# A change to a kernel

A Trainium2 kernel in raw Bass. Each change is traced through the code before it is run; then its result is given, and at the end why.

## The inputs

From the reference program:

~~~python
D_MODEL = 1024
BATCH = 1
SEQ = 512
DEPTH = 2
HEAD_DIM = 64
BLOCK = 128
A_Q_HEADS = 8
A_KV_HEADS = 2
A_WINDOW = 128
B_Q_HEADS = 8
B_KV_HEADS = 2
CMP_LEN = 32
CMP_STRIDE = 16
CMP_HIDDEN = 128
SLC_LEN = 64
N_SLC = 16
N_LOCAL_SLC = 2
B_WINDOW = 512
D_FF = 2816
CONV_WIDTH = 3
ROPE_THETA = 10000.0
EPS = 1e-6
TINY = 1e-30
A_WIDTH = A_Q_HEADS * HEAD_DIM
A_KV_WIDTH = A_KV_HEADS * HEAD_DIM
B_WIDTH = B_Q_HEADS * HEAD_DIM
B_KV_WIDTH = B_KV_HEADS * HEAD_DIM
N_NSA_GATES = 3 * B_Q_HEADS
IN_SIZES = (A_WIDTH, A_KV_WIDTH, A_KV_WIDTH,
            B_WIDTH, B_KV_WIDTH, B_KV_WIDTH, B_KV_WIDTH, B_KV_WIDTH, B_KV_WIDTH, B_KV_WIDTH,
            N_NSA_GATES, D_MODEL, D_MODEL)
IN_COLS = sum(IN_SIZES)
N_A_LAYERS = DEPTH // 2
N_B_LAYERS = DEPTH - N_A_LAYERS
DN_HEADS = 8
DN_HEAD_DIM = D_MODEL // DN_HEADS
DN_WIDTH = DN_HEADS * DN_HEAD_DIM
CONV_K = 4
DN_CHUNK = 64
DA_HEADS = 8
DA_HEAD_DIM = D_MODEL // (2 * DA_HEADS)
DA_V_DIM = 2 * DA_HEAD_DIM
Q_BLOCK = 128
def setup_inputs(seed=0):
    out = dict(first_inputs(seed))
    for name, value in second_inputs(seed + 1).items():
        if name != "x":
            out[name + "_2"] = value
    return out
def setup_inputs(seed=0):
    import zlib
    import numpy as np
    out = dict(_drawn_inputs(seed))
    spreads = {}
    factors = {'cmp_b1': 3.075,
     'ffn_conv_b': 3.242,
     'a_norm_w_2': 6.255,
     'b_lambda_2': 7.12,
     'b_subln_w_2': 6.424}
    for name, (base, spread) in spreads.items():
        noise = np.random.default_rng([zlib.crc32(name.encode()), seed]).standard_normal(out[name].shape)
        drawn = base * np.exp(spread * noise) if base else spread * noise
        out[name] = __import__('jax').numpy.asarray(drawn.astype(out[name].dtype))
    for name, factor in factors.items():
        out[name] = (out[name] * factor).astype(out[name].dtype)
    return out
~~~

## The kernel

This version passes the check below. Parts that the changes do not touch are left out, as marked.

~~~python
from contextlib import ExitStack, contextmanager
import math
import numpy as np
import concourse.bass as bass
from concourse import mybir
F32 = mybir.dt.float32
I32 = mybir.dt.int32
U32 = mybir.dt.uint32
F32R = mybir.dt.float32r
ALU = mybir.AluOpType
ACT = mybir.ActivationFunctionType
AX = mybir.AxisListType.X
P = 128
T = 512
NT = T // P
D = 1024
KD = D // P
LAYERS = 2
HD = 64
R = 8
HIGHS = 2
FF = 2816
PAIRS = FF // P
NC = 31
# ... lines 25 to 30 left out
QA, KA, QB, KS, KW, KC, VC, NFM = 0, 4, 5, 9, 10, 11, 12, 13
GATE_C, TM_COLS = 384, 408
S_LAYER = [13, 16, 4, 8, 8, 8, 2 * PAIRS, PAIRS]
LAYER_SLOTS = -(-sum(S_LAYER) // R) * R
LAYER_PAD = LAYER_SLOTS - sum(S_LAYER)
# ... lines 36 to 42 stand in the diff
for _n, _w in (("gains", 32), ("sinks", 8), ("conv", 4 * 2 * PAIRS), ("b1", 2), ("pos", 64),
               ("w2k", 256), ("w2v", 256)):
    SM[_n] = (_o, _o + _w)
    _o += _w
SM_COLS = _o
# ... lines 48 to 62 left out
class Book:
    def __init__(self):
        self.marks, self.per, self.count = {}, {}, {}
class Sequence:
    def __init__(self, eng, settled, old, new, *channels):
# ... lines 68 to 87 stand in the diff
            if not per:
# ... lines 89 to 96 stand in the diff
            moving = more if moving is None else moving + more
        assert total > 0, (ch, n)
        return total if moving is None else moving + total
    def at(self, mark, of=None, back=None, first=False):
        counts = self.old.marks.get(mark)
# ... lines 102 to 118 stand in the diff
                moving = v * (16 * per // R) if moving is None else moving + v * (16 * per // R)
        return n % R, value if moving is None else moving + value
    @contextmanager
    def loop(self, name, count):
        start = dict(self.n)
        self.eng.sem_inc(self.settled, 1)
        with self.eng.Fori(0, count) as v:
            self.loops.append((name, v))
            yield v
            self.loops.pop()
        self.new.count[name] = count
        for ch, n in self.n.items():
            per = n - start.get(ch, 0)
            self.new.per[(ch, name)] = per
            self.n[ch] = start.get(ch, 0) + per * count
# ... lines 134 to 152 stand in the diff
        def sb(name, shape, dt=F32):
            return ctx.enter_context(nc.sbuf_tensor(name, shape, dt))
        def semaphore(name):
            return ctx.enter_context(nc.semaphore(name))
        pe_done, act_done, dve_done, pool_done = (semaphore(n) for n in ("pe_done", "act_done", "dve_done", "pool_done"))
        slot_used = semaphore("slot_used")
        weights_cast, weights_split = semaphore("weights_cast"), semaphore("weights_split")
        settled = semaphore("settled")
        const_in, positions_in, x_in, small_in, ids_in, result_out = (
            semaphore(n) for n in ("const_in", "positions_in", "x_in", "small_in", "ids_in", "result_out"))
        numbers_placed, table_read = semaphore("numbers_placed"), semaphore("table_read")
        table_filled, rows_gathered, rows_scattered, rows_written, rows_back = (
# ... lines 165 to 170 stand in the diff
            return const[:, CC[name][0]:CC[name][1]]
        ident, ones, perm = cc("ident"), cc("ones"), cc("perm")
        small = sb("small", [P, max(SM_COLS, S2_COLS)])
        ids = sb("ids", [P, 8], I32)
        scratch = sb("scratch", [P, 4, 8], I32)
# ... lines 176 to 182 left out
        ring = sb("ring", [P, R, D])
# ... lines 184 to 189 left out
        def rounded(name, part):
            tiles, cols = part.shape[1:]
            twin = nc.alloc_sbuf_tensor_at(name, [P, tiles * cols], F32R, offset=arena_start + 4 * part.offset)
            return twin.rearrange("p (a c) -> p a c", a=tiles)
        used = [0]
        def take(*dims):
            n = int(np.prod(dims))
            start = used[0]
            used[0] += -(-n // 8) * 8
            assert used[0] <= ARENA, used[0]
            part = arena[:, start:start + n]
            if len(dims) > 1:
                letters = "abcd"[:len(dims)]
                part = part.rearrange(f"p ({' '.join(letters)}) -> p {' '.join(letters)}",
                                      **dict(zip(letters, dims)))
            return part
# ... lines 206 to 241 left out
        used[0] = 0
# ... lines 243 to 250 left out
        BETA, G, GC, EKD, EL, NBE = range(6)
        sc = take(6, 32)
# ... lines 253 to 261 left out
        used[0] = 0
# ... lines 263 to 273 left out
        rs3 = take(T)
        lam = take(160)
# ... lines 276 to 283 stand in the diff
        rc = take(24, NT)
        idx = take(JOBS)
# ... lines 286 to 302 stand in the diff
        yd = {m: nc.dram_tensor(f"rows_out_{m}", (2 * T, D), F32, kind="Internal").ap() for m in ("m0", "m1")}
        wstream = ins["wstream"]
# ... lines 305 to 313 left out
        UNITS = units()
# ... lines 315 to 319 left out
        def _(sp):
            seq = Sequence(sp, settled, old, new, "dma_const", "dma_pos", "dma_x", "dma_out", "dma_small")
# ... lines 322 to 328 stand in the diff
                sp.dma_start(ring[:, r, :], wstream[r]).then_inc(slot_in[r], 16)
            sp.dma_start(ids[:], ins["ids"]).then_inc(ids_in, seq.step("ids", ch="dma_ids", inc=16))
            for i, m in enumerate(("m0", "m1")):
                sp.dma_start(tab[m].rearrange("(p n) o -> p (n o)", p=P), ins["oob"]) \
                    .then_inc(table_filled[i], seq.step(f"{m}.table", ch=f"dma_tab{i}", inc=16))
# ... lines 334 to 367 stand in the diff
            sp.wait_ge(act_done, seq.at("layer_end.begin.act", first=True))
            sp.wait_ge(dve_done, seq.at("layer_end.begin.dve", first=True))
            sp.dma_start(small[:, 0:SM_COLS], ins["small"][1]).then_inc(small_in, seq.step(ch="dma_small", inc=16))
            fill(per_layer + 1, 2 * per_layer)
            sp.wait_ge(pe_done, seq.at("layer_end.begin.pe"))
            sp.wait_ge(slot_used, seq.at("layer_end.begin.pe", of="slot"))
            sp.wait_ge(act_done, seq.at("layer_end.begin.act"))
# ... lines 375 to 390 stand in the diff
        @blk.gpsimd
        def _(pool):
            seq = Sequence(pool, settled, old, new, "pool", "dma_t", "dma_i", "dma_g0", "dma_g1", "dma_y0", "dma_y1", "split", "stream_pool")
            seq.step(ch="stream_pool", inc=R)
            pool.sem_inc(pool_done, seq.step(inc=16))
            for i in range(2):
                pool.dma_start(scratch[:, i, :], ins["ids"]).then_inc(rows_gathered[i], seq.step(ch=f"dma_g{i}", inc=16))
# ... lines 398 to 401 left out
            def split(n):
                for _ in range(n):
                    c = seq.n["stream_pool"]
                    w = ring[:, c % R, :]
                    pool.wait_ge(weights_cast, seq.following("split"))
                    pool.tensor_tensor(ring_r[:, c % R, :], w, highs[:, c % HIGHS, :].bitcast(F32), ALU.subtract) \
                        .then_inc(weights_split, seq.step(ch="split"))
                    seq.step(ch="stream_pool")
# ... lines 410 to 423 left out
            def at(table):
                return bass.IndirectOffsetOnAxis(ap=table, axis=0)
            for m in ("m0", "m1"):
# ... lines 427 to 437 left out
                pool.dma_start(idx.bitcast(I32), tab[m].rearrange("(p n) o -> p (n o)", p=P)) \
                    .then_inc(table_read, seq.step(ch="dma_i", inc=16))
                pool.wait_ge(table_read, seq.so_far("dma_i"))
                pool.wait_ge(pool_done, seq.so_far())
                pool.wait_ge(rows_written[0], seq.at(f"{m}.hd0"))
                pool.wait_ge(rows_written[1], seq.at(f"{m}.hd1"))
                pool.wait_ge(dve_done, seq.at(f"{m}.rnd"))
                pool.wait_ge(pe_done, seq.at(f"{m}.ex.begin.pe"))
# ... lines 446 to 491 stand in the diff
        def _(pe):
# ... lines 493 to 498 stand in the diff
                pe.wait_ge(dve_done, seq.at(f"{stage}.begin.dve"))
            def slot():
                r, value = seq.arrival("slot")
                pe.wait_ge(slot_in[r], value)
                return ring[:, r, :]
# ... lines 504 to 508 left out
            def product(acc, lhs, rhs, start, stop):
                pe.matmul(acc, lhs[0], rhs[0], start=start, stop=False)
                pe.matmul(acc, lhs[0], rhs[1], start=False, stop=False)
                return pe.matmul(acc, lhs[1], rhs[0], start=False, stop=stop)
# ... lines 513 to 541 left out
            with seq.loop("layer", LAYERS):
# ... lines 543 to 576 left out
                with seq.loop("heads", 4) as j:
# ... lines 578 to 594 left out
                    def turn(u):
# ... lines 596 to 655 left out
                        tile("up", r, (oab8_r, h_r), inloop="up", first="n3")
# ... lines 657 to 770 left out
            def experts(m, xsrc):
# ... lines 772 to 778 left out
                for i in range(8):
                    t, half = i // 2, i % 2
# ... lines 781 to 791 left out
                              start=(t == 0), stop=True)
                for t in range(NT):
# ... lines 794 to 851 stand in the diff
                        pe.wait_ge(dve_done, seq.at(f"{m}.r{k - 4}"))
                    for t in range(NT):
                        if k == 0:
                            pe.wait_ge(dve_done, seq.at(f"{m}.yt{t}"))
                        mm = pe.transpose(psum[:, k % 4, t * P:(t + 1) * P], yt[:, t, k * P:(k + 1) * P], ident)
# ... lines 857 to 912 left out
            pe.sem_inc(settled, 1)
            for r in range(8):
                tile("wo2", r, (kda_r, oda_r), drained=dve_done, first="oo")
            layer_norm_sums("l1", sq3)
            experts("m1", x)
        @blk.scalar
        def _(act):
# ... lines 920 to 925 stand in the diff
                act.wait_ge(pe_done, seq.at(f"{stage}.begin.pe"))
                act.wait_ge(slot_used, seq.at(f"{stage}.begin.pe", of="slot"))
                act.wait_ge(dve_done, seq.at(f"{stage}.begin.dve"))
            def cast_weights():
                r, value = seq.arrival("stream_act")
                act.wait_ge(slot_in[r], value)
                act.wait_ge(slot_used, seq.following("stream_act", -1))
# ... lines 933 to 1127 left out
            with seq.loop("dn", 4) as i:
                def silu(r):
                    act.wait_ge(dve_done, seq.at(f"dn.v{r}"))
                    act.activation(qkvz[:, bass.ds(i * (8 * T) + r * T, T)], cdn[:, r % 4, :], ACT.Silu) \
                        .then_inc(act_done, seq.step(f"dn.s{r}"))
# ... lines 1133 to 1213 left out
            def experts(m):
# ... lines 1215 to 1218 left out
                for i in range(8):
                    t, half = i // 2, i % 2
# ... lines 1221 to 1225 left out
                for c in range(2):
                    act.dma_start(rows[c], htm) \
                        .then_inc(rows_written[c], seq.step(f"{m}.hd{c}", ch=f"dma_h{c}", inc=16))
                act.wait_ge(dve_done, seq.at(f"{m}.ge"))
                act.activation(rt[1][:, :, 0:NG], rt[0][:, :, 0:NG], ACT.Exp) \
                    .then_inc(act_done, seq.step(f"{m}.gx"))
# ... lines 1232 to 1257 stand in the diff
                        act.wait_ge(dve_done, seq.at(f"{m}.yt{t - 2}"))
                    act.dma_start(y2[:, t % 2], rows[t]) \
                        .then_inc(rows_back[t % 2], seq.step(f"{m}.y2{t}", ch=f"dma_b{t % 2}", inc=16))
                layer_norm(m, sq4, rs4)
            experts("m0")
            meet("kda")
            act.sem_inc(settled, 1)
# ... lines 1265 to 1288 left out
            with seq.loop("da", 4) as j:
                act.wait_ge(act_done, seq.so_far())
                for hh in range(2):
                    src = qda[:, bass.ds(j * (2 * T) + hh * T, T)]
# ... lines 1293 to 1341 left out
        def _(dve):
# ... lines 1343 to 1382 left out
            src = ang
            for c in (c1, c2, c3):
                dve.scalar_tensor_tensor(red, turns, -c, src, ALU.mult, ALU.add).then_inc(dve_done, seq.step())
                dve.wait_ge(dve_done, seq.so_far())
                src = red
# ... lines 1388 to 1397 left out
            with seq.loop("layer", LAYERS):
# ... lines 1399 to 1403 left out
                def build_blocks(kv):
                    dve.memset(blocks[kv], 0.0).then_inc(dve_done, seq.step())
                    dve.wait_ge(dve_done, seq.so_far())
                    for g in range(2):
                        p0 = HD * g
                        for half in range(2):
                            src = fm[p0:p0 + HD, (KC, VC)[kv], 16 * half:16 * half + 16 * NC] \
# ... lines 1411 to 1597 left out
            def step(*args, mark=None, op=None):
                op(*args).then_inc(dve_done, seq.step(mark))
                dve.wait_ge(dve_done, seq.so_far())
# ... lines 1601 to 1686 left out
                    dve.tensor_tensor(b["at"], psum[:, 4 * hh + 3, :], b["dm"], ALU.mult) \
# ... lines 1688 to 1725 left out
                            dve.scalar_tensor_tensor(b["R"], psum[:, 4 * hh, 0:P], c[:, NBE, t:t + 1],
                                                          b["vb"][:, cs], ALU.mult, ALU.add) \
# ... lines 1728 to 1759 left out
            def experts(m, which):
                meet(f"{m}.route")
                dve.wait_ge(act_done, seq.at(f"{m}.lgs"))
                TT, TS = dve.tensor_tensor, dve.tensor_scalar
# ... lines 1764 to 1807 left out
                count, n_jobs, ends, starts = (psum[:, 2, 0:NE], *(rt[5][:, q, :] for q in range(3)))
# ... lines 1809 to 1828 left out
                whole = rt[4].rearrange("p t c -> p (t c)")[:, 0:JOBS].bitcast(I32)
                step(jwork, cc("jobs").unsqueeze(2).to_broadcast([P, JOBS, NE]),
                     ends.unsqueeze(1).to_broadcast([P, JOBS, NE]), ALU.is_ge, op=TT)
                reduce(jobs, jwork, ALU.add)
                step(jobs, jobs, float(NE - 1), None, ALU.min, op=TS)
# ... lines 1834 to 1867 stand in the diff
                    step(yt[:, t, :], y2[:, t % 2, 0, :], col(12)[:, t:t + 1], None, ALU.mult, op=TS)
                    dve.scalar_tensor_tensor(yt[:, t, :], y2[:, t % 2, 1, :], col(13)[:, t:t + 1], yt[:, t, :],
                                                  ALU.mult, ALU.add).then_inc(dve_done, seq.step(f"{m}.yt{t}"))
# ... lines 1871 to 1986 left out
def head_pairs(w, axis):
    s = list(w.shape)
    split = w.reshape(s[:axis] + [2, 4, HD] + s[axis + 1:])
    return np.swapaxes(split, axis, axis + 1).reshape(s)
def lay_out(a):
    slots, smalls = [], []
    for l in range(LAYERS):
# ... lines 1994 to 1999 left out
        slots.append(by_token(np.concatenate([va, vsb, vwb, gn], axis=1)))
# ... lines 2001 to 2005 left out
        slots.append(np.concatenate([ba, bb], axis=2))
        slots.append(by_feature(a["w_out"][l]))
        up = by_feature(a["ffn_w_up"][l]).reshape(2, PAIRS, P, D).transpose(1, 0, 2, 3).reshape(2 * PAIRS, P, D)
# ... lines 2009 to 2066 left out
    for _ in range(3):
# ... lines 2068 to 2071 left out
        new = Book()
# ... lines 2073 to 2077 left out
~~~

## The check

Each version is built for the chip and then run in the instruction-level simulator with its race detector on. The run must end, and the outputs must be finite and agree with the reference within bounds. A version can fail by a data race, a semaphore race, a deadlock, NaN or inf, wrong values, a read of memory that it has not written, or a refusal by the build. The simulator fills memory that was never written with NaN and refuses most reads of bytes that still belong to an earlier tile.

## Change 1, to the kernel above

~~~diff
--- before.py
+++ after.py
@@ -36,7 +36,9 @@
 DH = 8
 NG, EPG, NE = 4, 8, 32
 JOBS = 48
-ROUNDS_MAX = 20
+SLOTS_JOB = 12
+JOBS_MIN, JOBS_MAX = 2, JOBS - 1
+LAST_MIN, LAST_MAX = JOBS_MIN - 1, JOBS_MAX - 1
 EFF = 512
 SM = {}
 _o = 0
@@ -68,20 +70,19 @@
         self.eng, self.settled, self.old, self.new = eng, settled, old, new
         self.n = {c: 0 for c in channels}
         self.chief, self.loops = channels[0], []
-        self.passed, self.extra = [], {}
     def step(self, mark=None, ch=None, inc=1):
         ch = ch or self.chief
         self.n[ch] = self.n.get(ch, 0) + inc
         if mark:
-            self.new.marks[mark] = {ch: (self.n[ch], [name for name, _ in self.loops], list(self.passed))}
+            self.new.marks[mark] = {ch: (self.n[ch], [name for name, _ in self.loops])}
         return inc
     def note(self, mark):
-        self.new.marks[mark] = {ch: (n, [name for name, _ in self.loops], list(self.passed))
+        self.new.marks[mark] = {ch: (n, [name for name, _ in self.loops])
                                 for ch, n in self.n.items() if not ch.startswith("dma")}
-    def value(self, ch, n, loops, passed, back=None):
+    def value(self, ch, n, loops, back=None):
         active = dict(self.loops)
         total, moving = n, None
-        for name in list(passed) + list(loops):
+        for name in loops:
             per = self.old.per.get((ch, name), 0)
             if name == back:
                 total -= per
@@ -89,8 +90,6 @@
                 continue
             if name in active:
                 more = active[name] * per
-            elif name in self.extra:
-                more = self.extra[name] * per
             else:
                 total += (self.old.count.get(name, 1) - 1) * per
                 continue
@@ -102,17 +101,17 @@
         if counts is None:
             return 1
         ch = of or next(iter(counts))
-        n, loops, passed = counts[ch]
-        return self.value(ch, n, [] if first else loops, passed, back)
+        n, loops = counts[ch]
+        return self.value(ch, n, [] if first else loops, back)
     def so_far(self, ch=None):
         ch = ch or self.chief
-        return self.value(ch, self.n[ch], [name for name, _ in self.loops], self.passed)
+        return self.value(ch, self.n[ch], [name for name, _ in self.loops])
     def following(self, ch, plus=1):
-        return self.value(ch, self.n[ch] + plus, [name for name, _ in self.loops], self.passed)
+        return self.value(ch, self.n[ch] + plus, [name for name, _ in self.loops])
     def arrival(self, ch):
         n = self.n[ch]
         value, moving = 16 * (n // R), None
-        for name, v in self.loops + [(name, self.extra[name]) for name in self.passed]:
+        for name, v in self.loops:
             per = self.old.per.get((ch, name), 0)
             if per:
                 assert per % R == 0, name
@@ -134,19 +133,6 @@
     def count_of(self, tile, low, high):
         self.eng.sem_inc(self.settled, 1)
         return self.eng.value_load(tile, min_val=low, max_val=high)
-    @contextmanager
-    def rounds(self, name, count):
-        start = dict(self.n)
-        self.eng.sem_inc(self.settled, 1)
-        self.extra[name] = self.eng.snap(count - 1)
-        with self.eng.Fori(0, count) as v:
-            self.loops.append((name, v))
-            yield v
-            self.loops.pop()
-        self.new.count[name] = 1
-        for ch, n in self.n.items():
-            self.new.per[(ch, name)] = n - start.get(ch, 0)
-        self.passed.append(name)
 def build(nc, ins, out, old, new):
     ctx = ExitStack()
     with ctx:
@@ -165,6 +151,13 @@
             [semaphore(f"{n}{i}") for i in range(2)]
             for n in ("table_filled", "rows_gathered", "rows_scattered", "rows_written", "rows_back"))
         slot_in = [semaphore(f"slot_in{r}") for r in range(R)]
+        expert_in = [[semaphore(f"expert_in{m}_{p}") for p in range(SLOTS_JOB)] for m in range(2)]
+        (expert_used, expert_cast, expert_split, rows_turned, rows_high, rows_low, gate_silu, hidden_made,
+         hidden_turned, hidden_high, hidden_low, output_out, gather_number, scatter_number) = (
+            [semaphore(f"{n}{m}") for m in range(2)]
+            for n in ("expert_used", "expert_cast", "expert_split", "rows_turned", "rows_high", "rows_low",
+                      "gate_silu", "hidden_made", "hidden_turned", "hidden_high", "hidden_low", "output_out",
+                      "gather_number", "scatter_number"))
         psum = ctx.enter_context(nc.psum_tensor("psum", [P, 8, 512], F32))
         const = sb("const", [P, CC_COLS])
         def cc(name):
@@ -276,8 +269,12 @@
         dcols = take(4, 16)
         sq3_r, oda_r, kda_r = rounded("sq3_r", sq3), rounded("oda_r", oda), rounded("kda_r", kda8)
         used[0] = 0
-        sq4 = take(KD, T)
-        htm = take(NT, D)
+        ew = take(SLOTS_JOB, D)
+        ehigh = take(SLOTS_JOB, D)
+        sq4 = ehigh[:, 0:4].rearrange("p a (b t) -> p (a b) t", t=T)
+        htm = ehigh[:, 4:8]
+        yt = ehigh[:, 8:12]
+        y2 = ew[:, 0:4].rearrange("p (a b) c -> p a b c", b=2)
         rs4 = take(T)
         lg = take(NT, 36)
         rt = [take(NT, 32) for _ in range(6)]
@@ -286,17 +283,20 @@
         jobs = take(JOBS)
         jwork = take(JOBS, NE)
         dest = take(2, NT)
-        gidx = take(2, 1)
-        sidx = take(2, 1)
+        gidx = take(1)
+        sidx = take(1)
         rnd = take(4)
-        xg = take(2, D)
-        xT = take(2, KD, P)
-        sg = take(2, EFF)
-        hs = take(2, EFF)
-        hT = take(2, 4, P)
-        ym = take(2, D)
-        y2 = take(2, 2, D)
-        yt = take(NT, D)
+        xg = take(D)
+        xT_high, xT_low = take(KD, P), take(KD, P)
+        sg = take(EFF)
+        hs = take(EFF)
+        hT_high, hT_low = take(4, P), take(4, P)
+        ym = take(D)
+        ew_r, ehigh_r = ([rounded(f"{name}_r{p}", part[:, p:p + 1])[:, 0] for p in range(SLOTS_JOB)]
+                         for name, part in (("ew", ew), ("ehigh", ehigh)))
+        xT_high_r, xT_low_r, hT_high_r, hT_low_r = (rounded(n, v) for n, v in (
+            ("xT_high_r", xT_high), ("xT_low_r", xT_low),
+            ("hT_high_r", hT_high), ("hT_low_r", hT_low)))
         blk = ctx.enter_context(nc.Block())
         tab = {m: nc.dram_tensor(f"table_{m}", (P * JOBS, 1), I32, kind="Internal").ap() for m in ("m0", "m1")}
         hd = {m: nc.dram_tensor(f"rows_in_{m}", (2 * T, D), F32, kind="Internal").ap() for m in ("m0", "m1")}
@@ -322,7 +322,7 @@
             sp.dma_start(const[:], ins["const"]).then_inc(const_in, seq.step("const", inc=16))
             sp.dma_start(posi, ins["positions"]).then_inc(positions_in, seq.step("posi", ch="dma_pos", inc=16))
             sp.dma_start(small[:, 0:SM_COLS], ins["small"][0]).then_inc(small_in, seq.step(ch="dma_small", inc=16))
-            new.marks["small"] = {"dma_small": (16, ["layer"], [])}
+            new.marks["small"] = {"dma_small": (16, ["layer"])}
             new.per[("dma_small", "layer")] = 16
             sp.dma_start(x[:], ins["xT"]).then_inc(x_in, seq.step("x0", ch="dma_x", inc=16))
             for r in range(R):
@@ -334,34 +334,38 @@
             per_layer = LAYER_SLOTS // R
             w13 = ins["moe_w13"].rearrange("(n p) c -> n p c", p=P)
             w2 = ins["moe_w2"].rearrange("(n p) c -> n p c", p=P)
-            more = []
             def used(turn, r):
-                value = turn * R + (r + 1)
-                for v in more:
-                    value = v + value
-                sp.wait_ge(slot_used, value)
+                sp.wait_ge(slot_used, turn * R + (r + 1))
             def fill(i0, i1):
                 with sp.Fori(i0, i1) as i:
                     for r in range(R):
-                        used(i + shift, r)
+                        used(i, r)
                         sp.dma_start(ring[:, r, :], wstream[bass.ds(i * R + r, 1)]
                                      .rearrange("o p n -> (o p) n")).then_inc(slot_in[r], 16)
-            def fill_experts(m, turn):
+            def fill_experts(m):
                 sp.wait_ge(dve_done, seq.at(f"m{m}.rnd"))
-                rounds = seq.count_of(rnd[0:1, 0:1].bitcast(I32), 1, ROUNDS_MAX)
-                with sp.Fori(0, rounds) as i:
-                    experts = [sp.value_load(jobs[0:1, bass.ds(i * 2 + ee, 1)].bitcast(I32), min_val=0, max_val=NE - 1)
-                               for ee in range(2)]
-                    for n in range(24):
-                        used(i * 3 + turn + n // R, n % R)
-                        if n < 16:
-                            src = w13[bass.ds(experts[n // 8] * 8 + (m * NE * 8 + n % 8), 1)]
-                        else:
-                            src = w2[bass.ds(experts[(n - 16) // 4] * 4 + (m * NE * 4 + n % 4), 1)]
-                        sp.dma_start(ring[:, n % R, :], src.rearrange("o p n -> (o p) n")) \
-                            .then_inc(slot_in[n % R], 16)
-                return rounds
-            shift = 0
+                last = seq.count_of(rnd[0:1, 0:1].bitcast(I32), LAST_MIN, LAST_MAX)
+                n = last + 1
+                def expert(job):
+                    return sp.value_load(jobs[0:1, bass.ds(job, 1)].bitcast(I32), min_val=0, max_val=NE - 1)
+                def load(p, src):
+                    sp.dma_start(ew[:, p, :], src.rearrange("o p n -> (o p) n")).then_inc(expert_in[m][p], 16)
+                def up_rows(e, k):
+                    return w13[bass.ds(e * 8 + (m * NE * 8 + k), 1)]
+                def down_rows(e, f):
+                    return w2[bass.ds(e * 4 + (m * NE * 4 + f), 1)]
+                first = expert(0)
+                for k in range(KD):
+                    load(k, up_rows(first, k))
+                with sp.Fori(0, last) as i:
+                    here, ahead = expert(i), expert(i + 1)
+                    for t in range(SLOTS_JOB):
+                        sp.wait_ge(expert_used[m], i * SLOTS_JOB + (9 + t))
+                        load((8 + t) % SLOTS_JOB, up_rows(ahead, t) if t < KD else down_rows(here, t - KD))
+                final = expert(last)
+                for f in range(4):
+                    sp.wait_ge(expert_used[m], last * SLOTS_JOB + (9 + f))
+                    load(8 + f, down_rows(final, f))
             fill(1, per_layer + 1)
             sp.wait_ge(pe_done, seq.at("layer_end.begin.pe", first=True))
             sp.wait_ge(slot_used, seq.at("layer_end.begin.pe", first=True, of="slot"))
@@ -375,16 +379,11 @@
             sp.wait_ge(dve_done, seq.at("layer_end.begin.dve"))
             sp.dma_start(small[:, 0:S2_COLS], ins["small2"]) \
                 .then_inc(small_in, seq.step("small2", ch="dma_small", inc=16))
-            turns_pair = 2 * 12 // R
             at_stream = 2 * per_layer
             for m, before in ((0, 40 // R), (1, 32 // R)):
                 fill(at_stream, at_stream + before)
                 at_stream += before
-                turn = at_stream + shift
-                rounds = fill_experts(m, turn)
-                seq.extra[f"m{m}.ex"] = sp.snap(rounds - 1)
-                more.append(sp.snap((rounds - 1) * (turns_pair * R)))
-                shift += turns_pair
+                fill_experts(m)
             sp.wait_ge(dve_done, seq.at("result"))
             sp.dma_start(out, x[:]).then_inc(result_out, seq.step(ch="dma_out", inc=16))
             sp.wait_ge(result_out, seq.so_far("dma_out"))
@@ -446,46 +445,42 @@
                 pool.wait_ge(slot_used, seq.at(f"{m}.ex.begin.pe", of="slot"))
                 pool.wait_ge(act_done, seq.at(f"{m}.ex.begin.act"))
                 pool.wait_ge(dve_done, seq.at(f"{m}.ex.begin.dve"))
-                rounds = seq.count_of(rnd[0:1, 0:1].bitcast(I32), 1, ROUNDS_MAX)
-                L = f"{m}.ex"
-                def number(dst, job):
+                last = seq.count_of(rnd[0:1, 0:1].bitcast(I32), LAST_MIN, LAST_MAX)
+                n = last + 1
+                mi = int(m[1])
+                def number(dst, job, numbered):
                     pool.sem_inc(settled, 1)
-                    pool.tensor_copy(dst.bitcast(I32), idx[:, bass.ds(job, 1)].bitcast(I32)) \
-                        .then_inc(pool_done, seq.step())
-                    pool.wait_ge(pool_done, seq.so_far())
+                    pool.tensor_copy(dst.bitcast(I32), idx[:, bass.ds(job, 1)].bitcast(I32)).then_inc(numbered, 1)
+                    pool.wait_ge(numbered, job + 1)
                     pool.sem_inc(settled, 1)
-                def gather(ee, mark):
-                    pool.indirect_dma_start(out=xg[:, ee, :], out_offset=None, in_=hd[m],
-                                                 in_offset=at(gidx[:, ee, :].bitcast(U32)),
-                                                 bounds_check=2 * T - 1, oob_is_err=False) \
-                        .then_inc(rows_gathered[ee], seq.step(f"{m}.{mark}", ch=f"dma_g{ee}", inc=16))
-                for ee in range(2):
-                    number(gidx[:, ee, :], ee)
-                    gather(ee, f"Gpre{ee}")
-                with seq.rounds(L, rounds) as i:
-                    seq.step(ch="stream_pool", inc=2 * 12)
-                    for ee in range(2):
-                        if ee:
-                            pool.wait_ge(pe_done, seq.at(f"{m}.T1"))
-                        else:
-                            pool.wait_ge(pe_done, seq.at(f"{m}.Tpre"))
-                            pool.wait_ge(pe_done, seq.at(f"{m}.T0n", back=L))
-                        pool.wait_ge(rows_gathered[ee], seq.so_far(f"dma_g{ee}"))
-                        number(gidx[:, ee, :], i * 2 + (ee + 2))
-                        gather(ee, f"G{ee}")
-                    for ee in range(2):
-                        pool.wait_ge(rows_scattered[ee], seq.so_far(f"dma_y{ee}"))
-                        number(sidx[:, ee, :], i * 2 + ee)
-                        pool.wait_ge(act_done, seq.at(f"{m}.ya{ee}"))
-                        pool.wait_ge(dve_done, seq.at(f"{m}.yd{ee}"))
-                        pool.sem_inc(settled, 1)
-                        pool.indirect_dma_start(out=yd[m], out_offset=at(sidx[:, ee, :].bitcast(U32)),
-                                                     in_=ym[:, ee, :], in_offset=None,
-                                                     bounds_check=2 * T - 1, oob_is_err=False) \
-                            .then_inc(rows_scattered[ee], seq.step(f"{m}.sc{ee}", ch=f"dma_y{ee}", inc=16))
-                for ee in range(2):
-                    pool.wait_ge(rows_gathered[ee], seq.so_far(f"dma_g{ee}"))
-                    pool.wait_ge(rows_scattered[ee], seq.so_far(f"dma_y{ee}"))
+                def gather(job):
+                    number(gidx, job, gather_number[mi])
+                    pool.indirect_dma_start(out=xg, out_offset=None, in_=hd[m],
+                                            in_offset=at(gidx.bitcast(U32)),
+                                            bounds_check=2 * T - 1, oob_is_err=False) \
+                        .then_inc(rows_gathered[mi], 16)
+                def scatter(job):
+                    number(sidx, job, scatter_number[mi])
+                    pool.wait_ge(output_out[mi], job + 2)
+                    pool.sem_inc(settled, 1)
+                    pool.indirect_dma_start(out=yd[m], out_offset=at(sidx.bitcast(U32)),
+                                            in_=ym, in_offset=None,
+                                            bounds_check=2 * T - 1, oob_is_err=False) \
+                        .then_inc(rows_scattered[mi], 16)
+                gather(0)
+                pool.wait_ge(rows_turned[mi], 1)
+                pool.wait_ge(rows_gathered[mi], 32)
+                gather(1)
+                with pool.Fori(0, last) as i:
+                    pool.wait_ge(rows_turned[mi], i + 2)
+                    pool.wait_ge(rows_gathered[mi], i * 16 + 48)
+                    gather(i + 2)
+                    pool.wait_ge(rows_scattered[mi], i * 16 + 16)
+                    scatter(i)
+                pool.wait_ge(rows_scattered[mi], n * 16)
+                scatter(last)
+                pool.wait_ge(rows_gathered[mi], n * 16 + 32)
+                pool.wait_ge(rows_scattered[mi], n * 16 + 16)
                 if m == "m0":
                     split(4 * 8)
         @blk.tensor
@@ -493,6 +488,8 @@
             seq = Sequence(pe, settled, old, new, "pe", "slot", "split_pe")
             pe.sem_inc(pe_done, seq.step(inc=64))
             pe.sem_inc(slot_used, seq.step(ch="slot", inc=R))
+            for mi in range(2):
+                pe.sem_inc(expert_used[mi], SLOTS_JOB)
             def meet(stage):
                 seq.note(f"{stage}.begin.pe")
                 pe.wait_ge(act_done, seq.at(f"{stage}.begin.act"))
@@ -794,58 +791,66 @@
                     mm = pe.matmul(psum[:, 2, 0:32], ones, rt[2][:, t, :], start=(t == 0), stop=(t == NT - 1))
                 mm.then_inc(pe_done, seq.step(f"{m}.rank"))
                 pe.wait_ge(dve_done, seq.at(f"{m}.rnd"))
-                rounds = seq.count_of(rnd[0:1, 0:1].bitcast(I32), 1, ROUNDS_MAX)
+                last = seq.count_of(rnd[0:1, 0:1].bitcast(I32), LAST_MIN, LAST_MAX)
+                n = last + 1
                 meet(f"{m}.ex")
-                def turn_x(ee, mark):
+                mi = int(m[1])
+                turned_b, up_b, down_b, hidden_b = (0, 1), (2, 3), (4, 5), 6
+                def turn_x():
                     for k in range(KD):
-                        mm = pe.transpose(psum[:, k // 4, (k % 4) * P:(k % 4 + 1) * P],
-                                          xg[:, ee, k * P:(k + 1) * P], ident)
-                    mm.then_inc(pe_done, seq.step(f"{m}.{mark}"))
-                L = f"{m}.ex"
-                pe.wait_ge(rows_gathered[0], seq.at(f"{m}.Gpre0"))
-                turn_x(0, "Tpre")
-                pe.wait_ge(dve_done, seq.at(f"{m}.xTpre"))
-                up_banks, down_banks = ((2, 3), (4, 7)), ((5, 6), (4, 7))
-                def up(ee, k):
-                    w = slot()
+                        mm = pe.transpose(psum[:, turned_b[k // 4], (k % 4) * P:(k % 4 + 1) * P],
+                                          xg[:, k * P:(k + 1) * P], ident)
+                    mm.then_inc(rows_turned[mi], 1)
+                def turn_h():
+                    for f in range(4):
+                        mm = pe.transpose(psum[:, hidden_b, f * P:(f + 1) * P], hs[:, f * P:(f + 1) * P], ident)
+                    mm.then_inc(hidden_turned[mi], 1)
+                def up(p, k, value):
+                    pe.wait_ge(expert_split[mi], value)
                     for half in range(2):
-                        mm = pe.matmul(psum[:, up_banks[ee][half], :], xT[:, ee, k, :],
-                                       w[:, half * EFF:(half + 1) * EFF], start=(k == 0), stop=(k == KD - 1))
-                    mm.then_inc(slot_used, seq.step(f"{m}.g{ee}", ch="slot"))
-                def turn_h(ee):
-                    pe.wait_ge(dve_done, seq.at(f"{m}.hs{ee}"))
+                        c = slice(half * EFF, (half + 1) * EFF)
+                        mm = product(psum[:, up_b[half], :], [xT_high_r[:, k, :], xT_low_r[:, k, :]],
+                                     [ehigh_r[p][:, c], ew_r[p][:, c]], k == 0, k == KD - 1)
+                    mm.then_inc(expert_used[mi], 1)
+                def down(p, f, value):
+                    pe.wait_ge(expert_split[mi], value)
+                    for half in range(2):
+                        c = slice(half * 512, (half + 1) * 512)
+                        mm = product(psum[:, down_b[half], :], [hT_high_r[:, f, :], hT_low_r[:, f, :]],
+                                     [ehigh_r[p][:, c], ew_r[p][:, c]], f == 0, f == 3)
+                    mm.then_inc(expert_used[mi], 1)
+                pe.wait_ge(rows_gathered[mi], 32)
+                turn_x()
+                pe.wait_ge(rows_high[mi], 1)
+                pe.wait_ge(rows_low[mi], 1)
+                for k in range(KD):
+                    if k == 6:
+                        pe.wait_ge(rows_gathered[mi], 48)
+                        turn_x()
+                    up(k, k, k + 1)
+                with pe.Fori(0, last) as i:
+                    pe.wait_ge(rows_high[mi], i + 2)
+                    pe.wait_ge(rows_low[mi], i + 2)
+                    pe.wait_ge(hidden_made[mi], i + 1)
+                    for t in range(KD):
+                        if t == 3:
+                            turn_h()
+                        if t == 6:
+                            pe.wait_ge(rows_gathered[mi], i * 16 + 64)
+                            turn_x()
+                        up((8 + t) % SLOTS_JOB, t, i * SLOTS_JOB + (9 + t))
+                    pe.wait_ge(hidden_high[mi], i + 1)
+                    pe.wait_ge(hidden_low[mi], i + 1)
+                    pe.wait_ge(output_out[mi], i + 1)
                     for f in range(4):
-                        mm = pe.transpose(psum[:, 2 + ee, f * P:(f + 1) * P], hs[:, ee, f * P:(f + 1) * P], ident)
-                    mm.then_inc(pe_done, seq.step(f"{m}.HT{ee}"))
-                def down(ee, f):
-                    w = slot()
-                    for half in range(2):
-                        mm = pe.matmul(psum[:, down_banks[ee][half], :], hT[:, ee, f, :],
-                                       w[:, half * 512:(half + 1) * 512], start=(f == 0), stop=(f == 3))
-                    mm.then_inc(slot_used, seq.step(f"{m}.z{ee}", ch="slot"))
-                with seq.rounds(L, rounds):
-                    pe.wait_ge(rows_gathered[1], seq.at(f"{m}.G1", back=L))
-                    pe.wait_ge(dve_done, seq.at(f"{m}.xT0n", back=L))
-                    turn_x(1, "T1")
-                    pe.wait_ge(act_done, seq.at(f"{m}.hT1", back=L))
-                    for k in range(KD):
-                        up(0, k)
-                    pe.wait_ge(dve_done, seq.at(f"{m}.xT1"))
-                    pe.wait_ge(act_done, seq.at(f"{m}.ya1", back=L))
-                    for k in range(KD):
-                        if k == 4:
-                            turn_h(0)
-                        up(1, k)
-                    pe.wait_ge(rows_gathered[0], seq.at(f"{m}.G0"))
-                    turn_x(0, "T0n")
-                    pe.wait_ge(act_done, seq.at(f"{m}.hT0"))
-                    for f in range(4):
-                        if f == 2:
-                            turn_h(1)
-                        down(0, f)
-                    pe.wait_ge(act_done, seq.at(f"{m}.hT1"))
-                    for f in range(4):
-                        down(1, f)
+                        down(4 + f, f, i * SLOTS_JOB + (17 + f))
+                pe.wait_ge(hidden_made[mi], n)
+                turn_h()
+                pe.wait_ge(hidden_high[mi], n)
+                pe.wait_ge(hidden_low[mi], n)
+                pe.wait_ge(output_out[mi], n)
+                for f in range(4):
+                    down(8 + f, f, last * SLOTS_JOB + (9 + f))
                 meet(f"{m}.back")
                 for k in range(KD):
                     if k >= 4:
@@ -920,6 +925,8 @@
             seq = Sequence(act, settled, old, new, "act", "dma_h0", "dma_h1", "dma_b0", "dma_b1", "cast", "stream_act")
             seq.step(ch="stream_act", inc=R)
             act.sem_inc(act_done, seq.step(inc=64))
+            for mi in range(2):
+                act.sem_inc(output_out[mi], 1)
             def meet(stage):
                 seq.note(f"{stage}.begin.act")
                 act.wait_ge(act_done, seq.so_far())
@@ -1232,26 +1239,52 @@
                 act.wait_ge(dve_done, seq.at(f"{m}.d"))
                 act.activation(rc[:, 9, :], rc[:, 8, :], ACT.Exp).then_inc(act_done, seq.step(f"{m}.e2"))
                 act.wait_ge(dve_done, seq.at(f"{m}.rnd"))
-                rounds = seq.count_of(rnd[0:1, 0:1].bitcast(I32), 1, ROUNDS_MAX)
+                last = seq.count_of(rnd[0:1, 0:1].bitcast(I32), LAST_MIN, LAST_MAX)
+                n = last + 1
                 meet(f"{m}.ex")
-                L = f"{m}.ex"
-                with seq.rounds(L, rounds):
-                    seq.step(ch="stream_act", inc=2 * 12)
-                    for ee in range(2):
-                        act.wait_ge(slot_used, seq.at(f"{m}.g{ee}"))
-                        act.activation(sg[:, ee, :], psum[:, (2, 4)[ee], :], ACT.Silu) \
-                            .then_inc(act_done, seq.step(f"{m}.sg{ee}"))
-                        act.wait_ge(pe_done, seq.at(f"{m}.HT{ee}"))
-                        act.activation(hT[:, ee].rearrange("p f c -> p (f c)"), psum[:, 2 + ee, :], ACT.Copy) \
-                            .then_inc(act_done, seq.step(f"{m}.hT{ee}"))
-                    for ee in range(2):
-                        act.wait_ge(slot_used, seq.at(f"{m}.z{ee}"))
-                        act.wait_ge(rows_scattered[ee], seq.at(f"{m}.sc{ee}", back=L))
-                        act.activation(ym[:, ee, 0:512], psum[:, (5, 4)[ee], :], ACT.Copy) \
-                            .then_inc(act_done, seq.step(f"{m}.ya{ee}"))
+                mi = int(m[1])
+                def cast(p, landed):
+                    act.wait_ge(expert_in[mi][p], landed)
+                    act.activation(ehigh_r[p], ew[:, p, :], ACT.Copy).then_inc(expert_cast[mi], 1)
+                def rows_out(job):
+                    act.wait_ge(rows_turned[mi], job + 1)
+                    act.activation(xT_high_r.rearrange("p k c -> p (k c)"), psum[:, 0:2, :].rearrange("p b c -> p (b c)"),
+                                   ACT.Copy).then_inc(rows_high[mi], 1)
+                def silu(used):
+                    act.wait_ge(expert_used[mi], used)
+                    act.activation(sg, psum[:, 2, :], ACT.Silu).then_inc(gate_silu[mi], 1)
+                def hidden_out(job):
+                    act.wait_ge(hidden_turned[mi], job + 1)
+                    act.activation(hT_high_r.rearrange("p f c -> p (f c)"), psum[:, 6, :], ACT.Copy) \
+                        .then_inc(hidden_high[mi], 1)
+                def result_out(job, used):
+                    act.wait_ge(expert_used[mi], used)
+                    act.wait_ge(rows_scattered[mi], job * 16 + 16)
+                    act.activation(ym, psum[:, 4:6, :].rearrange("p b c -> p (b c)"), ACT.Copy) \
+                        .then_inc(output_out[mi], 1)
+                act.wait_ge(rows_written[0], seq.at(f"{m}.hd0"))
+                act.wait_ge(rows_written[1], seq.at(f"{m}.hd1"))
+                rows_out(0)
+                for c in range(10):
+                    cast(c, 16)
+                silu(SLOTS_JOB + KD)
+                rows_out(1)
+                with act.Fori(0, last) as i:
+                    for t in range(SLOTS_JOB):
+                        if t == 3:
+                            hidden_out(i)
+                        if t == 8:
+                            silu(i * SLOTS_JOB + 28)
+                            rows_out(i + 2)
+                        p = (10 + t) % SLOTS_JOB
+                        cast(p, i * 16 + (16 if t < 2 else 32))
+                    result_out(i, i * SLOTS_JOB + 32)
+                for p in (10, 11):
+                    cast(p, n * 16)
+                hidden_out(last)
+                result_out(last, n * SLOTS_JOB + SLOTS_JOB)
                 meet(f"{m}.back")
-                act.wait_ge(rows_scattered[0], seq.at(f"{m}.sc0"))
-                act.wait_ge(rows_scattered[1], seq.at(f"{m}.sc1"))
+                act.wait_ge(rows_scattered[mi], n * 16 + 16)
                 rows = yd[m].rearrange("(t p c) d -> t p c d", p=P, c=2)
                 for t in range(NT):
                     if t >= 2:
@@ -1834,34 +1867,42 @@
                 dve.tensor_copy(whole, jobs).then_inc(dve_done, seq.step())
                 dve.wait_ge(dve_done, seq.so_far())
                 step(jobs.bitcast(I32), whole, op=dve.tensor_copy)
-                step(rc[:, 20, 0:1], ends[:, NE - 1:NE], 1.0, None, ALU.add, op=TS)
-                step(rnd[:, 1:2].bitcast(I32), rc[:, 20, 0:1], op=dve.tensor_copy)
-                step(rnd[:, 0:1].bitcast(I32), rnd[:, 1:2].bitcast(I32), 1, None, ALU.logical_shift_right,
-                     op=TS, mark=f"{m}.rnd")
-                rounds = seq.count_of(rnd[0:1, 0:1].bitcast(I32), 1, ROUNDS_MAX)
+                step(rnd[:, 1:2], ends[:, NE - 1:NE], -1.0, None, ALU.add, op=TS)
+                step(rnd[:, 0:1].bitcast(I32), rnd[:, 1:2], op=dve.tensor_copy, mark=f"{m}.rnd")
+                last = seq.count_of(rnd[0:1, 0:1].bitcast(I32), LAST_MIN, LAST_MAX)
+                n = last + 1
                 meet(f"{m}.ex")
-                L = f"{m}.ex"
-                def x_out(ee, mark):
-                    for half in range(2):
-                        dve.tensor_copy(xT[:, ee].rearrange("p k c -> p (k c)")[:, 512 * half:512 * half + 512],
-                                             psum[:, half, :]).then_inc(dve_done, seq.step(f"{m}.{mark}"))
-                dve.wait_ge(pe_done, seq.at(f"{m}.Tpre"))
-                x_out(0, "xTpre")
-                with seq.rounds(L, rounds):
-                    dve.wait_ge(pe_done, seq.at(f"{m}.T1"))
-                    x_out(1, "xT1")
-                    for ee in range(2):
-                        dve.wait_ge(slot_used, seq.at(f"{m}.g{ee}"))
-                        dve.wait_ge(act_done, seq.at(f"{m}.sg{ee}"))
-                        TT(hs[:, ee, :], sg[:, ee, :], psum[:, (3, 7)[ee], :], ALU.mult) \
-                            .then_inc(dve_done, seq.step(f"{m}.hs{ee}"))
-                    dve.wait_ge(pe_done, seq.at(f"{m}.T0n"))
-                    x_out(0, "xT0n")
-                    for ee in range(2):
-                        dve.wait_ge(slot_used, seq.at(f"{m}.z{ee}"))
-                        dve.wait_ge(rows_scattered[ee], seq.at(f"{m}.sc{ee}", back=L))
-                        dve.tensor_copy(ym[:, ee, 512:D], psum[:, (6, 7)[ee], :]) \
-                            .then_inc(dve_done, seq.step(f"{m}.yd{ee}"))
+                mi = int(m[1])
+                def split(p, value):
+                    dve.wait_ge(expert_cast[mi], value)
+                    TT(ew_r[p], ew[:, p, :], ehigh_r[p].bitcast(F32), ALU.subtract).then_inc(expert_split[mi], 1)
+                def rows_rest(job):
+                    dve.wait_ge(rows_high[mi], job + 1)
+                    TT(xT_low_r.rearrange("p k c -> p (k c)"), psum[:, 0:2, :].rearrange("p b c -> p (b c)"),
+                       xT_high_r.rearrange("p k c -> p (k c)").bitcast(F32), ALU.subtract).then_inc(rows_low[mi], 1)
+                def gated(job):
+                    dve.wait_ge(gate_silu[mi], job + 1)
+                    TT(hs, sg, psum[:, 3, :], ALU.mult).then_inc(hidden_made[mi], 1)
+                def hidden_rest(job):
+                    dve.wait_ge(hidden_high[mi], job + 1)
+                    TT(hT_low_r.rearrange("p f c -> p (f c)"), psum[:, 6, :],
+                       hT_high_r.rearrange("p f c -> p (f c)").bitcast(F32), ALU.subtract).then_inc(hidden_low[mi], 1)
+                rows_rest(0)
+                for c in range(10):
+                    split(c, c + 1)
+                gated(0)
+                rows_rest(1)
+                with dve.Fori(0, last) as i:
+                    for t in range(SLOTS_JOB):
+                        if t == 3:
+                            hidden_rest(i)
+                        if t == 8:
+                            gated(i + 1)
+                            rows_rest(i + 2)
+                        split((10 + t) % SLOTS_JOB, i * SLOTS_JOB + (11 + t))
+                for c in range(2):
+                    split(10 + c, last * SLOTS_JOB + (11 + c))
+                hidden_rest(last)
                 meet(f"{m}.back")
                 for t in range(NT):
                     dve.wait_ge(rows_back[t % 2], seq.at(f"{m}.y2{t}"))
~~~

### Trace

1. Inventory of the diff.
- Constants: `SLOTS_JOB = 12`, last job bounded to 1..46. `Sequence` loses `passed`, `extra` and `rounds`.
- Semaphores: 24 `expert_in` and 14 pairs are added.
- Arena: `ew` and `ehigh` (12 × D each). `sq4`, `htm`, `yt` and `y2` become views of them. `xg`, `sg`, `hs`, `ym` become single, and f32r twins are added.
- SP: experts load into `ew`, and the ring keeps only `wstream`.
- Pool: one gather and one scatter per job.
- PE: banks 0,1 turned rows; 2,3 up; 4,5 down; 6 hidden; three-term products.
- ACT: casts, row/hidden copies, SiLU, output.
- DVE: low parts, gating, and `rnd` = jobs − 1.

2. Job count. `ends[NE-1] - 1` goes to `rnd[:,1:2]`, `step` waits, and the integer copy carries the mark `rnd`. 1024 row assignments in blocks of 128 over 32 experts need between 8 and 39 jobs, so `last` lies within 1..46. The furthest gather is `i + 2` = `last + 1` ≤ 47, inside `JOBS` = 48. `expert(i + 1)` reaches only `last`.

3. SP slots. The prologue loads 0..7. Trip i, t loads slot (8+t)%12 as load 8+12i+t. Its previous tenant is load 12i+t−4, so 12i+t−3 uses are needed. With PE's initial 12 that is 12i+t+9, exactly `i * SLOTS_JOB + (9 + t)`. The tail `last*12 + (9+f)` continues the series. Total 8 + 12·last + 4 = 12n.

4. PE order against those slots. Trip 0 ups use slots 8,9,10,11,0,1,2,3, and the downs use 4..7. SP puts `up_rows(ahead)` and `down_rows(here)` in the same places. Twelve per trip keeps this fixed, and the tail uses 8..11 on both sides.

5. Are the landed values right? ACT casts 0..9 at 16. In trip 0, t=0,1 takes slots 10,11 at 16, and t=2..11 takes 0..9 at 32. Trip 5: slots 10,11 at 96, the rest at 112. The tail at `n*16` is landing n. Each `expert_in` has only one DMA in flight, since reloading waits on `expert_used`. A DMA's full 16 is what shows its data landed, and every wait uses full multiples.

6. Cast and split. DVE split j waits `expert_cast` j+1: 1..10, then 12i+11+t, then last·12+11+c. PE waits k+1, 12i+9+t, 12i+17+f, last·12+9+f, which is use index plus one. `ehigh_r[p]` is rewritten only after the new `ew` load, itself after PE's use. `ew_r[p]` overwrites `ew[:, p]` elementwise after the cast has read it.

7. Gathers. `rows_gathered` starts with the scratch DMA's 16, then gather k brings 32+16k. PE waits 32, 48, and 64+16i for job i+2. Pool refills `xg` only after `rows_turned` i+2 for gather(i+2), so job i+1 was already read. `gidx` is rewritten after the previous gather's completion, and `number` waits job+1.

8. Could ACT overwrite `xT_high` under PE? `silu` waits 20 before `rows_out(1)`, covering all eight ups of job 0. In the loop it waits 12i+28 = 12 + 8 + 12i + 8, all ups of job i+1. DVE's `rows_rest` follows `rows_high`, so `xT_low` is covered too.

9. Banks 0,1: `turn_x` in trip i follows `rows_high`/`rows_low` ≥ i+2, so both readers finished with job i+1. Banks 2,3: the next ups follow `hidden_made` i+1, which itself follows SiLU. Bank 6: `turn_h` for i+1 comes after `hidden_high` and `hidden_low` i+1. Banks 4,5: downs wait `output_out` i+1, with ACT's initial 1, so result i−1 has been copied. ACT and DVE read a shared bank in sequence, through `rows_high` or `hidden_high`; this avoids the PSUM collision described by the Trainium skill's PSUM page.

10. Single buffers. `sg` is rewritten after 12i+28, and PE had already needed `hidden_made` i+1. `hs` is rewritten by `gated(i+1)` after that same use count, later than `turn_h`; the TensorE page gives matmul completion in program order. `hT_high` is rewritten after `hidden_turned` i+2, behind the downs of i. `ym` is rewritten after `rows_scattered` 16(job+1).

11. Deadlock by hand, trip 0. PE enters with `rows_high` 2 and `hidden_made` 1. Ups t=0..2 need splits 9..11, and DVE gives the eleventh at loop t=0. `turn_h` then frees `hidden_out(0)`, and ACT casts through t=7, giving 18 splits. PE needs 16 to finish the ups. The t=6 gather(2) needs only `rows_turned` 2. `silu` 28 passes, `rows_out(2)` passes at `rows_turned` 3, and casts t=8..11 need SP waits 17..20, which are reached. Downs need 20 splits, and `result_out` waits 32. A middle trip shifts all by 12. Pool scatters job i−1 after `result_out(i-1)`, which precedes trip i's needs.

12. Last job. Loop trip last−1 gives `hidden_made` n and `output_out` n. The tail casts give 12n. `turn_h`, four downs and `result_out(last, 12n+12)` match the uses. Scatters end at 16n+16, the value Pool and ACT wait for. The initial 16 for `rows_scattered` is in omitted lines.

13. Overlays, now that the expert matmuls raise neither `pe_done` nor `slot_used`. ACT's `y2` DMAs into `ew` 0..3 follow `result_out`'s wait on every PE use, which implies every split. DVE writes `yt` (`ehigh` 8..11) after `rows_back`, hence after the same wait. `sq4` is written by ACT later still. `htm` (`ehigh` 4..7) is overwritten by casts after both `rows_written` waits.

14. SP writes `ew` from `rnd`, before the `ex` meeting. DVE passed the route meeting first, and PE's `xsrc` transposes and rank matmul precede `rnd`. At m1, `ew` rows used as m0's `y2` were consumed long before.

15. PE transposes `yt` into banks 0,1, last read by `rows_out(last+1)` and `rows_rest(last+1)`. PE waited `hidden_low` n, raised by DVE after that read; the DVE queue is strict FIFO, and `rows_rest` itself needed ACT's `rows_high`.

16. Ring turns. Removing `shift` and the 24-slot steps from PE, ACT, Pool and SP together leaves turn numbers contiguous: 40 slots, then 32, at the same `wstream` index.

17. Operand legality. Two-bank PSUM reads of 1024 fp32 are allowed per instruction. DVE takes one PSUM input, matmul outputs are 512 wide, and GpSimd touches no PSUM. The inner `result_out` shadows the semaphore only inside ACT's function. Printed semaphores stay near 86.

18. Unwritten gather rows: `xg` moved, and padding rows keep whatever it held. An initialising memset may be among the omitted Pool lines; nothing printed decides it. The new expert takes sum to about 34,000 floats (about 133 KiB), and `ARENA` is omitted, so the space total cannot be formed.

19. Weighing. No printed line yields a fault. The riskiest access is the in-place `ew` slot shared by SP's DMA, DVE's remainder and PE; `sp.wait_ge(expert_used[m], i * SLOTS_JOB + (9 + t))` closes it. Residual risk lies in the arena size and the initial contents of `xg`. The forecast is a pass.

Verdict before the run: it passes the check (chance of passing: 80 in 100).

### Result

The version passed the check. It also gave the right result on a Trainium2 chip.

## Why change 1 passed

A near version was refused by the build:

~~~text
negative_wait: it waits on a semaphore against a negative constant, or a register that may be negative, for which a chip waits for ever: leave such a wait out: ['DVE_tmp_12646', 'DVE_tmp_13325', 'PE_tmp_6199', 'PE_tmp_6208', 'PE_tmp_6217', 'PE_tmp_7684', 'PE_tmp_7693', 'PE_tmp_7702', 'SP_tmp_590', 'SP_tmp_600', 'SP_tmp_610', 'SP_tmp_961', 'SP_tmp_973', 'SP_t
~~~

From that version to this one (the hunks that bear on the fault; 8 others are left out):

~~~diff
--- before.py
+++ after.py
@@ -39,4 +39,5 @@
 SLOTS_JOB = 12
 JOBS_MIN, JOBS_MAX = 2, JOBS - 1
+LAST_MIN, LAST_MAX = JOBS_MIN - 1, JOBS_MAX - 1
 EFF = 512
 SM = {}
@@ -344,5 +345,6 @@
             def fill_experts(m):
                 sp.wait_ge(dve_done, seq.at(f"m{m}.rnd"))
-                n = seq.count_of(rnd[0:1, 0:1].bitcast(I32), JOBS_MIN, JOBS_MAX)
+                last = seq.count_of(rnd[0:1, 0:1].bitcast(I32), LAST_MIN, LAST_MAX)
+                n = last + 1
                 def expert(job):
                     return sp.value_load(jobs[0:1, bass.ds(job, 1)].bitcast(I32), min_val=0, max_val=NE - 1)
@@ -356,12 +358,12 @@
                 for k in range(KD):
                     load(k, up_rows(first, k))
-                with sp.Fori(0, sp.snap(n - 1)) as i:
+                with sp.Fori(0, last) as i:
                     here, ahead = expert(i), expert(i + 1)
                     for t in range(SLOTS_JOB):
                         sp.wait_ge(expert_used[m], i * SLOTS_JOB + (9 + t))
                         load((8 + t) % SLOTS_JOB, up_rows(ahead, t) if t < KD else down_rows(here, t - KD))
-                final = expert(sp.snap(n - 1))
+                final = expert(last)
                 for f in range(4):
-                    sp.wait_ge(expert_used[m], n * SLOTS_JOB + (f - 3))
+                    sp.wait_ge(expert_used[m], last * SLOTS_JOB + (9 + f))
                     load(8 + f, down_rows(final, f))
             fill(1, per_layer + 1)
@@ -789,5 +792,6 @@
                 mm.then_inc(pe_done, seq.step(f"{m}.rank"))
                 pe.wait_ge(dve_done, seq.at(f"{m}.rnd"))
-                n = seq.count_of(rnd[0:1, 0:1].bitcast(I32), JOBS_MIN, JOBS_MAX)
+                last = seq.count_of(rnd[0:1, 0:1].bitcast(I32), LAST_MIN, LAST_MAX)
+                n = last + 1
                 meet(f"{m}.ex")
                 mi = int(m[1])
@@ -847,5 +851,5 @@
                 pe.wait_ge(output_out[mi], n)
                 for f in range(4):
-                    down(8 + f, f, n * SLOTS_JOB + (f - 3))
+                    down(8 + f, f, last * SLOTS_JOB + (9 + f))
                 meet(f"{m}.back")
                 for k in range(KD):
@@ -1863,6 +1868,8 @@
                 dve.wait_ge(dve_done, seq.so_far())
                 step(jobs.bitcast(I32), whole, op=dve.tensor_copy)
-                step(rnd[:, 0:1].bitcast(I32), ends[:, NE - 1:NE], op=dve.tensor_copy, mark=f"{m}.rnd")
-                n = seq.count_of(rnd[0:1, 0:1].bitcast(I32), JOBS_MIN, JOBS_MAX)
+                step(rnd[:, 1:2], ends[:, NE - 1:NE], -1.0, None, ALU.add, op=TS)
+                step(rnd[:, 0:1].bitcast(I32), rnd[:, 1:2], op=dve.tensor_copy, mark=f"{m}.rnd")
+                last = seq.count_of(rnd[0:1, 0:1].bitcast(I32), LAST_MIN, LAST_MAX)
+                n = last + 1
                 meet(f"{m}.ex")
                 mi = int(m[1])
@@ -1895,6 +1902,6 @@
                         split((10 + t) % SLOTS_JOB, i * SLOTS_JOB + (11 + t))
                 for c in range(2):
-                    split(10 + c, n * SLOTS_JOB + (c - 1))
-                hidden_rest(n - 1)
+                    split(10 + c, last * SLOTS_JOB + (11 + c))
+                hidden_rest(last)
                 meet(f"{m}.back")
                 for t in range(NT):
~~~

The tightest place is the last job after each `Fori(0, last)`. The version counts it from `last`: `last * SLOTS_JOB + (9 + f)` on SP and PE, `last * SLOTS_JOB + (11 + c)` on DVE. With `n = last + 1`, these equal the near version's `n * SLOTS_JOB + (f - 3)` and `n * SLOTS_JOB + (c - 1)`, so the series in the loop continues: for `last` = 7, SP waits for 93 to 96.

The near version had negative addends: f = 0, 1, 2 on SP and PE, c = 0 on DVE. The message names three SP, three PE and one DVE register for a pass, then the same pattern again (SP's second group is cut off), likely one set for each of `m0` and `m1`. The real totals were positive: with `JOBS_MIN` 2, the least are 21 and 23. Likely the builder judged the form of the expression and not its value. The rule comes from the message: a wait may not be against a negative constant or a register that may be negative.

With jobs − 1 stored and the tail counted from `last`, every printed tail addend is positive. The slots stay safe because use and reload advance by 12 per trip on all engines.

The trace in hindsight. The forecast was right. Steps 3, 6 and 12 decided it by continuing the counts into the tail; none asked whether a wait could look negative. Step 11, "casts t=8..11 need SP waits 17..20": slots 6 to 9 need 19, 20, 21, 22. Step 11, "needs only rows_turned 2": `gather(2)` also waits for `rows_gathered` 48. Step 11, "shifts all by 12": slot counts do; `rows_gathered` moves by 16, `rows_high` by 1. Step 15, "into banks 0,1": `k % 4` uses 0 to 3; `hidden_made` n covers 2 and 3. Steps 12, 14 and 16 rested partly on left-out lines. The result settles the doubts of step 18 on arena space and `xg` contents.

To carry over. When a loop's tail is peeled and its semaphore targets come from a runtime count, check the value and also the sign of each addend; count from the last index when counting from the total would need a negative addend.
